# MoE token dispatch and gather: persistent semaphores for the Pool-queue DMAs, and expert token loads moved to the ScalarE queue

A Trainium2 kernel in raw Bass, reviewed for correctness before it was run.

## The reference

~~~python
import math
import jax, jax.numpy as jnp
from jax import lax
import numpy as np
D_MODEL = 1024
BATCH = 1
SEQ = 512
DEPTH = 2
HEAD_DIM = 64
MIX_WIDTH = D_MODEL
HG_WIDTH = MIX_WIDTH // 4
S5_WIDTH = MIX_WIDTH // 4
ATTN_WIDTH = MIX_WIDTH - HG_WIDTH - S5_WIDTH
HG_HEADS = HG_WIDTH // HEAD_DIM
HG_CHUNK = 16
ATTN_HEADS = ATTN_WIDTH // HEAD_DIM
KV_HEADS = 2
KV_WIDTH = KV_HEADS * HEAD_DIM
Q_BLOCK = 128
ROPE_THETA = 10000.0
GRID_W = 64
S5_CH_PER_GROUP = 16
S5_GROUPS = S5_WIDTH // S5_CH_PER_GROUP
S5_STATE = 64
N_EXPERT_GROUPS = 4
EXPERTS_PER_GROUP = 8
N_EXPERTS = N_EXPERT_GROUPS * EXPERTS_PER_GROUP
TOP_K_IN_GROUP = 2
EXPERT_FF = D_MODEL // 2
MOE_BLOCK = 128
NORM_EPS = 1e-6
IN_SPLITS = (HG_WIDTH, HG_WIDTH, HG_WIDTH, HG_WIDTH, HG_WIDTH, ATTN_WIDTH, KV_WIDTH, KV_WIDTH, S5_WIDTH)
IN_WIDTH = sum(IN_SPLITS)
IN_OFFSETS = tuple(sum(IN_SPLITS[:i + 1]) for i in range(len(IN_SPLITS) - 1))
kernel_name = "hybrid_hgrn2_gqa_s5_hmoe_encoder"
def rms_norm(x, g):
    xf = x.astype(jnp.float32)
    y = xf * lax.rsqrt(jnp.mean(xf * xf, axis=-1, keepdims=True) + NORM_EPS)
    return (y * g.astype(jnp.float32)).astype(x.dtype)
def split_heads(t, n_heads):
    B, S, _ = t.shape
    return t.reshape(B, S, n_heads, -1).transpose(0, 2, 1, 3)
def gla_chunkwise(q, k, v, log_f):
    B, H, S, dk = q.shape
    dv = v.shape[-1]
    n_chunks = S // HG_CHUNK
    rs = lambda t: t.reshape(B, H, n_chunks, HG_CHUNK, t.shape[-1])
    q, k, v, log_f = rs(q), rs(k), rs(v), rs(log_f)
    b = jnp.cumsum(log_f, axis=3)
    b_last = b[:, :, :, -1:, :]
    q_dec = q * jnp.exp(b)
    k_dec = k * jnp.exp(-b)
    scores = jnp.einsum('bhntd,bhnsd->bhnts', q_dec, k_dec)
    mask = jnp.tril(jnp.ones((HG_CHUNK, HG_CHUNK), dtype=bool))
    scores = jnp.where(mask, scores, 0.0)
    o_intra = jnp.einsum('bhnts,bhnsv->bhntv', scores, v)
    k_end = k * jnp.exp(b_last - b)
    chunk_kv = jnp.einsum('bhntd,bhntv->bhndv', k_end, v)
    chunk_decay = jnp.exp(b_last[:, :, :, 0, :])
    def step(state, inp):
        dec, kv = inp
        return dec[..., None] * state + kv, state
    _, s_start = lax.scan(step, jnp.zeros((B, H, dk, dv), jnp.float32),
                          (jnp.moveaxis(chunk_decay, 2, 0), jnp.moveaxis(chunk_kv, 2, 0)))
    s_start = jnp.moveaxis(s_start, 0, 2)
    o_inter = jnp.einsum('bhntd,bhndv->bhntv', q_dec, s_start)
    return (o_intra + o_inter).reshape(B, H, S, dv)
def hgrn2_mixer(q, i, g, zf, zb, lb, norm_g):
    B, S, _ = q.shape
    qh = split_heads(jax.nn.silu(q.astype(jnp.float32)), HG_HEADS)
    vh = split_heads(i.astype(jnp.float32), HG_HEADS)
    def log_forget(z, lbd):
        return jnp.logaddexp(jnp.log1p(-lbd) + jax.nn.log_sigmoid(z.astype(jnp.float32)), jnp.log(lbd))
    lf_f = split_heads(log_forget(zf, lb[0]), HG_HEADS)
    lf_b = split_heads(log_forget(zb, lb[1]), HG_HEADS)
    flip = lambda t: jnp.flip(t, axis=2)
    o_f = gla_chunkwise(qh, -jnp.expm1(lf_f), vh, lf_f)
    o_b = flip(gla_chunkwise(flip(qh), flip(-jnp.expm1(lf_b)), flip(vh), flip(lf_b)))
    o = (o_f + o_b).transpose(0, 2, 1, 3)
    gate = jax.nn.silu(g.astype(jnp.float32)).reshape(B, S, HG_HEADS, HEAD_DIM)
    o = rms_norm(o, norm_g) * gate
    return o.reshape(B, S, HG_WIDTH).astype(q.dtype)
def axial_rope_tables(S):
    rows_count = S // GRID_W
    rows = jnp.repeat(jnp.arange(rows_count, dtype=jnp.float32), GRID_W)
    cols = jnp.tile(jnp.arange(GRID_W, dtype=jnp.float32), rows_count)
    pairs = HEAD_DIM // 4
    freqs = jnp.power(jnp.float32(ROPE_THETA), -jnp.arange(pairs, dtype=jnp.float32) / pairs)
    ang = jnp.concatenate([rows[:, None] * freqs, cols[:, None] * freqs], axis=-1)
    return jnp.cos(ang), jnp.sin(ang)
def apply_rope(x, cos, sin):
    xf = x.astype(jnp.float32).reshape(*x.shape[:-1], HEAD_DIM // 2, 2)
    x0, x1 = xf[..., 0], xf[..., 1]
    c, s = cos[None, :, None, :], sin[None, :, None, :]
    return jnp.stack([x0 * c - x1 * s, x0 * s + x1 * c], axis=-1).reshape(x.shape)
def gqa_attention(q, k, v, q_gain, k_gain, cos, sin):
    B, S, _ = q.shape
    G = ATTN_HEADS // KV_HEADS
    qh = apply_rope(rms_norm(q.reshape(B, S, ATTN_HEADS, HEAD_DIM), q_gain), cos, sin)
    kh = apply_rope(rms_norm(k.reshape(B, S, KV_HEADS, HEAD_DIM), k_gain), cos, sin).transpose(0, 2, 1, 3)
    vh = v.reshape(B, S, KV_HEADS, HEAD_DIM).astype(jnp.float32).transpose(0, 2, 1, 3)
    n_blocks = S // Q_BLOCK
    qb = qh.reshape(B, n_blocks, Q_BLOCK, KV_HEADS, G, HEAD_DIM).transpose(1, 0, 3, 4, 2, 5)
    scale = HEAD_DIM ** -0.5
    def attend(q_blk):
        s = jnp.einsum('bkgqd,bksd->bkgqs', q_blk, kh) * scale
        p = jax.nn.softmax(s, axis=-1)
        return jnp.einsum('bkgqs,bksd->bkgqd', p, vh)
    o = lax.map(attend, qb)
    return o.transpose(1, 0, 4, 2, 3, 5).reshape(B, S, ATTN_WIDTH).astype(q.dtype)
def _linear_combine(left, right):
    a_l, b_l = left
    a_r, b_r = right
    return a_r * a_l, a_r * b_l + b_r
def s5_mixer(u, a_re, a_im, log_dt, b_re, b_im, c_re, c_im, d_skip, w_glu, b_glu):
    B, S, _ = u.shape
    uf = u.astype(jnp.float32)
    ug = uf.reshape(B, S, S5_GROUPS, S5_CH_PER_GROUP).astype(jnp.complex64)
    y = d_skip.astype(jnp.float32) * uf
    for d in range(2):
        lam = lax.complex(a_re[d].astype(jnp.float32), a_im[d].astype(jnp.float32))
        dt = jnp.exp(log_dt[d].astype(jnp.float32))[:, None]
        lam_bar = jnp.exp(lam * dt)
        b_mat = lax.complex(b_re[d].astype(jnp.float32), b_im[d].astype(jnp.float32))
        b_bar = ((lam_bar - 1.0) / lam)[..., None] * b_mat
        bu = jnp.einsum('bsgc,gpc->sbgp', ug, b_bar)
        a = jnp.broadcast_to(lam_bar[None, None], (S, 1, S5_GROUPS, S5_STATE))
        _, states = lax.associative_scan(_linear_combine, (a, bu), axis=0, reverse=(d == 1))
        c_mat = lax.complex(c_re[d].astype(jnp.float32), c_im[d].astype(jnp.float32))
        y = y + jnp.real(jnp.einsum('sbgp,gcp->bsgc', states, c_mat)).reshape(B, S, S5_WIDTH)
    z = jax.nn.gelu(y)
    out = z * jax.nn.sigmoid(z @ w_glu.astype(jnp.float32) + b_glu.astype(jnp.float32))
    return out.astype(u.dtype)
def hier_moe(h, w_rg, b_rg, w_re, b_re, w_gate, w_up, w_down):
    B, S, D = h.shape
    T = B * S
    hf = h.reshape(T, D)
    tok = jnp.arange(T, dtype=jnp.int32)
    g_logits = (hf @ w_rg + b_rg).astype(jnp.float32)
    g_prob = jax.nn.softmax(g_logits, axis=-1)
    g_sel = jnp.argmax(g_logits, axis=-1).astype(jnp.int32)
    p_group = g_prob[tok, g_sel]
    e_logits = (hf @ w_re + b_re).astype(jnp.float32).reshape(T, N_EXPERT_GROUPS, EXPERTS_PER_GROUP)
    top_val, top_idx = lax.top_k(e_logits[tok, g_sel], TOP_K_IN_GROUP)
    gate = p_group[:, None] * jax.nn.softmax(top_val, axis=-1)
    expert_id = g_sel[:, None] * EXPERTS_PER_GROUP + top_idx.astype(jnp.int32)
    n_assign = T * TOP_K_IN_GROUP
    flat_e = expert_id.reshape(n_assign)
    flat_w = gate.reshape(n_assign)
    flat_tok = jnp.repeat(tok, TOP_K_IN_GROUP)
    order = jnp.argsort(flat_e)
    sorted_e, sorted_tok, sorted_w = flat_e[order], flat_tok[order], flat_w[order]
    counts = jnp.bincount(flat_e, length=N_EXPERTS)
    padded = ((counts + MOE_BLOCK - 1) // MOE_BLOCK) * MOE_BLOCK
    starts = jnp.cumsum(counts) - counts
    pends = jnp.cumsum(padded)
    pstarts = pends - padded
    dest = pstarts[sorted_e] + (jnp.arange(n_assign, dtype=jnp.int32) - starts[sorted_e])
    n_blocks = -(-n_assign // MOE_BLOCK) + N_EXPERTS
    n_rows = n_blocks * MOE_BLOCK
    buf_tok = jnp.full((n_rows,), T, jnp.int32).at[dest].set(sorted_tok)
    buf_w = jnp.zeros((n_rows,), jnp.float32).at[dest].set(sorted_w)
    blk_e = jnp.minimum(jnp.searchsorted(pends, jnp.arange(n_blocks, dtype=jnp.int32) * MOE_BLOCK, side='right'),
                        N_EXPERTS - 1)
    x_pad = jnp.concatenate([hf, jnp.zeros((1, D), hf.dtype)], axis=0)
    def expert_block(args):
        rows, e = args
        xb = x_pad[rows]
        return (jax.nn.silu(xb @ w_gate[e]) * (xb @ w_up[e])) @ w_down[e]
    ys = lax.map(expert_block, (buf_tok.reshape(n_blocks, MOE_BLOCK), blk_e))
    ys = ys.reshape(n_rows, D) * buf_w[:, None].astype(ys.dtype)
    out = jax.ops.segment_sum(ys, buf_tok, num_segments=T + 1)[:T]
    return out.reshape(B, S, D)
def setup_inputs(seed: int = 0) -> dict:
    key = jax.random.key(seed)
    ks = jax.random.split(key, 32)
    f32 = jnp.float32
    nrm = lambda k, shape, scale: scale * jax.random.normal(k, shape, f32)
    L = DEPTH
    return {
        "x": nrm(ks[0], (BATCH, SEQ, D_MODEL), 1.0),
        "norm1_g": 1.0 + nrm(ks[1], (L, D_MODEL), 0.02),
        "w_in": nrm(ks[2], (L, D_MODEL, IN_WIDTH), D_MODEL ** -0.5),
        "hgrn_lower_bounds": nrm(ks[3], (L, 2, HG_WIDTH), 0.5),
        "hgrn_norm_g": 1.0 + nrm(ks[4], (L, HEAD_DIM), 0.02),
        "attn_q_norm_g": 1.0 + nrm(ks[5], (L, HEAD_DIM), 0.02),
        "attn_k_norm_g": 1.0 + nrm(ks[6], (L, HEAD_DIM), 0.02),
        "s5_a_re": -0.5 + nrm(ks[7], (L, 2, S5_GROUPS, S5_STATE), 0.01),
        "s5_a_im": jnp.pi * jnp.arange(S5_STATE, dtype=f32) + nrm(ks[8], (L, 2, S5_GROUPS, S5_STATE), 0.01),
        "s5_log_dt": jax.random.uniform(ks[9], (L, 2, S5_GROUPS), f32, math.log(1e-3), math.log(1e-1)),
        "s5_b_re": nrm(ks[10], (L, 2, S5_GROUPS, S5_STATE, S5_CH_PER_GROUP), (2 * S5_CH_PER_GROUP) ** -0.5),
        "s5_b_im": nrm(ks[11], (L, 2, S5_GROUPS, S5_STATE, S5_CH_PER_GROUP), (2 * S5_CH_PER_GROUP) ** -0.5),
        "s5_c_re": nrm(ks[12], (L, 2, S5_GROUPS, S5_CH_PER_GROUP, S5_STATE), 0.5),
        "s5_c_im": nrm(ks[13], (L, 2, S5_GROUPS, S5_CH_PER_GROUP, S5_STATE), 0.5),
        "s5_d": nrm(ks[14], (L, S5_WIDTH), 1.0),
        "s5_w_glu": nrm(ks[15], (L, S5_WIDTH, S5_WIDTH), S5_WIDTH ** -0.5),
        "s5_b_glu": nrm(ks[16], (L, S5_WIDTH), 0.01),
        "w_out": nrm(ks[17], (L, MIX_WIDTH, D_MODEL), MIX_WIDTH ** -0.5),
        "norm2_g": 1.0 + nrm(ks[18], (L, D_MODEL), 0.02),
        "router_group_w": nrm(ks[19], (L, D_MODEL, N_EXPERT_GROUPS), D_MODEL ** -0.5),
        "router_group_b": nrm(ks[20], (L, N_EXPERT_GROUPS), 0.01),
        "router_expert_w": nrm(ks[21], (L, D_MODEL, N_EXPERTS), D_MODEL ** -0.5),
        "router_expert_b": nrm(ks[22], (L, N_EXPERTS), 0.01),
        "expert_w_gate": nrm(ks[23], (L, N_EXPERTS, D_MODEL, EXPERT_FF), D_MODEL ** -0.5),
        "expert_w_up": nrm(ks[24], (L, N_EXPERTS, D_MODEL, EXPERT_FF), D_MODEL ** -0.5),
        "expert_w_down": nrm(ks[25], (L, N_EXPERTS, EXPERT_FF, D_MODEL), EXPERT_FF ** -0.5),
        "final_norm_g": 1.0 + nrm(ks[26], (D_MODEL,), 0.02),
    }
def reference(x, norm1_g, w_in, hgrn_lower_bounds, hgrn_norm_g, attn_q_norm_g, attn_k_norm_g,
              s5_a_re, s5_a_im, s5_log_dt, s5_b_re, s5_b_im, s5_c_re, s5_c_im, s5_d, s5_w_glu, s5_b_glu,
              w_out, norm2_g, router_group_w, router_group_b, router_expert_w, router_expert_b,
              expert_w_gate, expert_w_up, expert_w_down, final_norm_g):
    S = x.shape[1]
    cos, sin = axial_rope_tables(S)
    lb_all = jnp.cumsum(jax.nn.softmax(hgrn_lower_bounds.astype(jnp.float32), axis=0), axis=0)
    lb_all = lb_all - lb_all[0:1]
    for l in range(DEPTH):
        h = rms_norm(x, norm1_g[l])
        proj = h @ w_in[l]
        hg_q, hg_i, hg_g, hg_ff, hg_fb, a_q, a_k, a_v, s5_u = jnp.split(proj, IN_OFFSETS, axis=-1)
        o_a = hgrn2_mixer(hg_q, hg_i, hg_g, hg_ff, hg_fb, lb_all[l], hgrn_norm_g[l])
        o_b = gqa_attention(a_q, a_k, a_v, attn_q_norm_g[l], attn_k_norm_g[l], cos, sin)
        o_c = s5_mixer(s5_u, s5_a_re[l], s5_a_im[l], s5_log_dt[l], s5_b_re[l], s5_b_im[l],
                       s5_c_re[l], s5_c_im[l], s5_d[l], s5_w_glu[l], s5_b_glu[l])
        mixed = jnp.concatenate([o_a, o_b, o_c], axis=-1)
        x = x + (mixed @ w_out[l]).astype(x.dtype)
        h = rms_norm(x, norm2_g[l])
        x = x + hier_moe(h, router_group_w[l], router_group_b[l], router_expert_w[l], router_expert_b[l],
                         expert_w_gate[l], expert_w_up[l], expert_w_down[l]).astype(x.dtype)
    return rms_norm(x, final_norm_g)
_drawn_inputs = setup_inputs
def setup_inputs(seed=0):
    import zlib
    import numpy as np
    out = dict(_drawn_inputs(seed))
    spreads = {}
    factors = {'attn_q_norm_g': 4.516,
     'attn_k_norm_g': 8.0,
     's5_a_re': 8.0,
     's5_b_glu': 8.0,
     'router_group_b': 2.792,
     'final_norm_g': 2.8}
    for name, (base, spread) in spreads.items():
        noise = np.random.default_rng([zlib.crc32(name.encode()), seed]).standard_normal(out[name].shape)
        drawn = base * np.exp(spread * noise) if base else spread * noise
        out[name] = __import__('jax').numpy.asarray(drawn.astype(out[name].dtype))
    for name, factor in factors.items():
        out[name] = (out[name] * factor).astype(out[name].dtype)
    return out
~~~

## The kernel before

This version failed with a semaphore race:

~~~text
SemaphoreRace: Pool (I-4383) drains, which waits for semaphore $203 s_sct to reach 256, the software DGE's count for the DMAs it queued on it, but the semaphore is at 128 after being decremented or cleared without a dma_reset: on hardware Pool is still waiting (dma_reset the semaphore before clearing it).
~~~

Parts that the change does not touch are left out, as marked.

~~~python
from contextlib import ExitStack
import numpy as np
import concourse.bass as bass
from concourse import mybir
F32 = mybir.dt.float32
I32 = mybir.dt.int32
ALU = mybir.AluOpType
ACT = mybir.ActivationFunctionType
AX = mybir.AxisListType
P = 128
D = 1024
T = 512
L = 2
NB = T // P
KT = D // P
HD = 64
HG = 4
CH = 16
NCH = T // CH
CB = P // CH
QH = 8
G5 = 16
C5 = 16
DG = 2 * G5
SC = 8
NK = T // SC
NPOW = SC + 1
NE = 32
EG = 4
EPG = NE // EG
FF = 512
FT = FF // P
CAP = 64
NOVER = (2 * T) // CAP - 1
NROWS = (NE + NOVER) * CAP
RW = EG + NE
EPS = 1e-6
SCALE = HD ** -0.5
BIG = 1000.0
NEG = 1.0e30
TWO_PI = 2.0 * np.pi
ROUND = 12582912.0
# ... lines 43 to 48 left out
CONST, CONST_W = _cols([
# ... lines 50 to 53 left out
PACK, PACK_W = _cols([
# ... lines 55 to 59 left out
def trunk(nc, x_in, w_in, w_out, pack, s5p, gains, final_g, wg, wu, wd, consts, out):
    ctx = ExitStack()
    with ctx:
        def sb(name, shape, dt=F32):
            return ctx.enter_context(nc.sbuf_tensor(name, shape, dt))
        def sem(name):
            return ctx.enter_context(nc.semaphore(name))
        u_dram = nc.dram_tensor("u_scratch", (G5, C5, SC, NK), F32).ap()
        y_dram = nc.dram_tensor("y_scratch", (G5, C5, SC, NK), F32).ap()
        xbuf = nc.dram_tensor("dispatched_tokens", (NROWS, D), F32).ap()
        ybuf = nc.dram_tensor("expert_rows", (NROWS, D), F32).ap()
# ... lines 71 to 75 left out
        C = sb("consts_sb", [P, CONST_W])
# ... lines 77 to 95 left out
        Z = [tile(raw, 512 * i) for i in range(HG)]
# ... lines 97 to 148 left out
        rt = [qd[:, 160 * i:160 * i + 160] for i in range(12)]
        xg = [tile(raw, 1024 * i, 1024) for i in range(2)]
        xT = [raw[:, 2048 + 512 * i:2560 + 512 * i].rearrange("p (k c) -> p k c", k=KT) for i in range(2)]
        e_e = tile(raw, 3072)
# ... lines 153 to 156 left out
        pb = [ctx.enter_context(nc.psum_tensor(f"bank{i}", [P, 512], F32)) for i in range(8)]
        s_boot = sem("boot_loads")
        s_zero = sem("zero_tile")
        s_xz = sem("xbuf_zeroed")
        s_fin_g = sem("final_gain_loaded")
        s_fa = sem("final_act")
        s_fd = sem("final_dve")
        s_out = sem("out_stored")
        with nc.Block() as block:
            @block.sync
            def _(sp):
                sp.dma_start(C[:, :], consts).then_inc(s_boot, 16)
                sp.dma_start(x[:, :, :], x_in.rearrange("(b p) d -> p b d", p=P)).then_inc(s_boot, 16)
                sp.wait_ge(s_boot, 32)
                sp.wait_ge(s_zero, 1)
                for i in range(NROWS // CAP):
                    sp.dma_start(xbuf[CAP * i:CAP * i + CAP, :], hbuf[0:CAP, 0:D]).then_inc(s_xz, 16)
                for i in range(NE, NROWS // CAP):
                    sp.dma_start(ybuf[CAP * i:CAP * i + CAP, :], hbuf[0:CAP, 0:D]).then_inc(s_xz, 16)
                sp.wait_ge(s_xz, 16 * (NROWS // CAP + NOVER))
            @block.gpsimd
            def _(pool):
                nc.gpsimd.memset(hbuf[0:CAP, 0:D], 0.0).then_inc(s_zero, 1)
        nc.all_engine_barrier()
        names = dict(
            pack="parameters loaded", gain1="norm 1 gain row loaded", gain2="norm 2 gain row loaded",
            s5p="S5 parameters loaded", rstd="ACT: norm 1 scales", h="DVE: h rows of a block",
            pe="PE: h^T and projection groups", ev_d="DVE: groups evacuated", ev_a="ACT: groups evacuated",
            dve="DVE: own chain", act="ACT: own chain", pool="Pool: own chain",
            lb_e="ACT: lower bound exp", lb="DVE: lower bounds ready",
            sig_e="ACT: exp(-z) of a sigmoid job", sig_r="DVE: exp(-z) read", q_silu="DVE: silu(q) of a pair",
            q_copy="ACT: silu(q) copied to both halves", f_ready="DVE: forget gates of a head",
            f_split="Pool: scan operands of a head", head="DVE: decayed q, k of a head",
            r_sq="ACT: rope squares", r_y="DVE: rope gained tile", r_pe="PE: rope sums and swap",
            r_rs="ACT: rope rstd", r_done="DVE: rope tile done",
            ke_t="PE: k_end transposed", ke_e="ACT: k_end^T evacuated", hs_pe="PE: HGRN scores",
            hs_m="DVE: HGRN scores masked", vb="Pool: chunk-spread v", kv="PE: chunk k v of a block",
            kv_e="ACT: chunk k v evacuated", dec="Pool: decay rows", state="DVE: chunk states",
            ho="PE: HGRN outputs of a head", ho_b="ACT: backward output copied", ho_s="DVE: HGRN output of a pair",
            ho_q="ACT: HGRN squares", ho_m="PE: HGRN square sums", ho_r="ACT: HGRN rstd", o_a="DVE: o_a of a pair",
            k_dup="ACT: k^T halves duplicated", qk="PE: attention scores", mx="DVE: row maxima",
            ex="ACT: probabilities", pn="DVE: probabilities scaled", pt="PE: probabilities transposed",
            pt_e="ACT: transposed probabilities evacuated", pv="PE: attention output of a unit",
            o_b="ACT: o_b of a pair", u_out="u stored", u_in="u by chunk loaded",
            dt="ACT: S5 step sizes", ang="Pool: S5 angles", lam="ACT: S5 moduli, sines", den="Pool: S5 denominators",
            inv="DVE: S5 inverse denominators", bc="Pool: S5 Bt^T and Ct", tab="Pool: S5 rotations",
            kp="PE: S5 kernels of a bank", ke="S5 kernels evacuated", kdiag="DVE: S5 kernel diagonal",
            m5="S5 chunk matrix loaded", rho="Pool: S5 decay rows", bt="PE: Bt of a bank", bt_e="Bt evacuated",
            xin="PE: S5 chunk inputs of a quarter", rot="DVE: S5 inputs rotated", z="DVE: S5 scanned",
            zs="PE: S5 states swapped", xs="DVE: S5 states", y5="PE: S5 outputs", y5_e="S5 outputs evacuated",
            y_out="y stored", y_in="y loaded", ge="DVE: gelu argument", gx="ACT: gelu exp", z5="DVE: gelu",
            glu="PE: GLU products", glx="ACT: GLU exp", o_c="DVE: o_c of a tile",
            wo="PE: output projection groups", res="DVE: residual added", rstd2="ACT: norm 2 scales",
            h2="DVE: h rows", h2t="PE: h^T tiles", h2_d="DVE: h^T evacuated", h2_a="ACT: h^T evacuated",
            rl="PE: router logits", gs="DVE: group logits less maximum", gx2="ACT: group exp",
            sel="DVE: experts selected", sx="ACT: exp of the second's difference", cnt="PE: positions and counts",
            dest="DVE: destinations and weights", sct="tokens dispatched", xt="PE: expert tokens transposed",
            xt_e="ACT: expert tokens evacuated", gu="PE: gate and up", ee="ACT: exp(-gate)", er="DVE: exp(-gate) read",
            ec="DVE: expert chain", hid="DVE: hidden rows", ht="PE: hidden transposed", ht_e="DVE: hidden^T evacuated",
            dn="PE: down", ye="ACT: expert rows evacuated", stored="ACT: every expert row stored", gath="expert rows gathered",
            moe="DVE: MoE residual")
        s = {k: sem(f"s_{k}") for k in names}
        slot = [sem(f"slot{i}") for i in range(6)]
        xg_in = [sem(f"xg{i}") for i in range(2)]
        y_out = [sem(f"y_rows{i}_stored") for i in range(2)]
        def flat(ap):
            return ap.rearrange("p a b -> p (a b)")
        def linker(engine, semaphore):
            at = [0]
            def link(ins):
                at[0] += 1
                ins.then_inc(semaphore, 1)
                engine.wait_ge(semaphore, at[0])
            return link
        NG = KT + 18
        def wait_evacuated(engine, n):
            if n % 2 == 0:
                engine.wait_ge(s["ev_d"], n // 2 + 1)
            else:
                engine.wait_ge(s["ev_a"], n // 2 + 1)
        def weights(i):
            width = 512 if i < 4 else 256
            return ring[:, i, 0:8 * width].rearrange("p (k c) -> p k c", k=KT)
        w_o = [ring[:, 4 + i, :].rearrange("p (k c) -> p k c", k=KT) for i in range(2)]
# ... lines 241 to 243 left out
        LOADS = [1, 1, 1, 1, 2, 1]
        NU = QH * NB
        RTI = [12, 13, 20, 21, 8, 9, 10, 11]
# ... lines 247 to 253 left out
        def evac_views(n):
# ... lines 255 to 265 left out
            return target[n], bank[:, :]
        def sync_program(sp, layer):
            for i in range(5):
                width = 4096 if i < 4 else 2048
                sp.dma_start(ring[:, i, 0:width], w_in[layer, :, 4096 * i:4096 * i + width]).then_inc(slot[i], 16)
            wait_evacuated(sp, 24)
            wait_evacuated(sp, 25)
# ... lines 273 to 281 left out
            for i in range(2):
                sp.dma_start(ring[:, 4 + i, :], w_out[layer, i]).then_inc(slot[4 + i], 16)
            sp.dma_start(gB[:, :], gains[layer, 1]).then_inc(s["gain2"], 16)
            sp.wait_ge(s["ho"], HG)
            sp.dma_start(s5, s5p[layer]).then_inc(s["s5p"], 16)
            sp.wait_ge(s["kdiag"], 1)
            for t in range(SC):
                rows = slice(C5 * t, C5 * t + C5)
                sp.dma_start(M5[rows, :, C5 * t:P].rearrange("p g (i c) -> p g i c", c=C5),
                             Kf[:, :, 0:SC - t, :]).then_inc(s["m5"], 16)
                if t:
                    sp.dma_start(M5[rows, :, 0:C5 * t].rearrange("p g (i c) -> p g i c", c=C5),
                                 Kb[:, :, SC - 1 - t:SC - 1, :]).then_inc(s["m5"], 16)
            sp.wait_ge(s["y5_e"], 2)
# ... lines 296 to 298 left out
            for i in range(2):
                sp.dma_start(yT[i], y_dram[8 * i:8 * i + 8].rearrange("g c t k -> (g c) (t k)")).then_inc(s["y_in"], 16)
            first_e = sp.snap(layer * NE)
            second_e = sp.snap(layer * NE + 1)
            sp.dma_start(ring[:, 0, :], wg_f[first_e]).then_inc(slot[0], 16)
            sp.dma_start(ring[:, 1, :], wu_f[first_e]).then_inc(slot[1], 16)
# ... lines 305 to 308 left out
            sp.dma_start(ring[:, 5, :], wd_f[second_e]).then_inc(slot[5], 16)
            with sp.Fori(1, NE // 2) as j:
                for odd in range(2):
                    e = sp.snap(layer * NE + j * 2 + odd)
# ... lines 313 to 315 left out
                    sp.dma_start(ring[:, 3 * odd + 1, :], wu_f[e]).then_inc(slot[3 * odd + 1], 16)
                    sp.wait_ge(s["dn"], used)
                    sp.dma_start(ring[:, 3 * odd + 2, :], wd_f[e]).then_inc(slot[3 * odd + 2], 16)
            sp.wait_ge(s["dn"], NE)
            n_over = sp.value_load(over_i[0:1, NOVER:NOVER + 1], min_val=0, max_val=NOVER)
            with sp.If(n_over > 0):
                with sp.Fori(0, n_over) as i:
                    e_over = sp.value_load(over_i[0:1, bass.ds(i, 1)], min_val=0, max_val=NE - 1)
                    e = sp.snap(layer * NE + e_over)
                    used = sp.snap(i + NE)
                    sp.wait_ge(s["dn"], used)
                    sp.dma_start(ring[:, 0, :], wg_f[e]).then_inc(slot[0], 16)
                    sp.dma_start(ring[:, 1, :], wu_f[e]).then_inc(slot[1], 16)
                    sp.dma_start(ring[:, 2, :], wd_f[e]).then_inc(slot[2], 16)
        def tensor_program(pe, layer):
            mm, tr = nc.tensor.matmul, nc.tensor.transpose
            def rope(j):
# ... lines 333 to 337 left out
                pe.wait_ge(s["r_y"], j + 1)
                mm(pb[7][:, :], cst("rope_swap"), rope_x[j], start=True, stop=True).then_inc(s["r_pe"], 1)
            pe.wait_ge(s["h"], NB)
            for n in range(KT):
# ... lines 342 to 373 left out
            def hgrn_in(hh):
# ... lines 375 to 392 left out
                for b in range(NB):
# ... lines 394 to 397 left out
                    mm(pb[NB - 1 - b][HD:P, :].rearrange("p (c v) -> p c v", c=CB), kT[:, P * b + HD:P * b + P], rev,
                       start=True, stop=True).then_inc(s["kv"], 1)
            def hgrn_out(hh):
                pe.wait_ge(s["hs_m"], hh + 1)
# ... lines 402 to 428 left out
            for p in range(2):
                pe.wait_ge(s["ho_q"], p + 1)
                mm(pb[5 + p][:, :], cst("head_ones"), o_rs[p], start=True, stop=True).then_inc(s["ho_m"], 1)
            def scores(u):
                a, b = divmod(u, NB)
# ... lines 434 to 439 left out
                mm(pb[u % 2][:, :], aq[a // 2][r, P * b:P * b + P], k_dup[a // 4][r, :],
                   start=True, stop=True).then_inc(s["qk"], 1)
            def values(u):
                a, b = divmod(u, NB)
# ... lines 444 to 546 left out
            last.then_inc(s["cnt"], 1)
            def tokens(e, par, loads):
                free = pe.snap(e - 1) if not isinstance(e, int) or e >= 2 else None
                landed = pe.snap(loads * 16)
                pe.wait_ge(xg_in[par], landed)
                if free is not None:
                    pe.wait_ge(s["xt_e"], free)
                pe.wait_ge(s["dest"], 1)
                mm(pb[par][:, 0:CAP], xg[par][0:CAP, 0::KT], ident[0:CAP, 0:CAP], start=True, stop=True)
                for k in range(1, KT):
                    last = tr(pb[par][:, CAP * k:CAP * k + CAP], xg[par][0:CAP, k::KT], ident[0:CAP, 0:CAP])
                last.then_inc(s["xt"], 1)
            def gate_up(e, par, loads):
                done, free = pe.snap(e + 1), (pe.snap(e - 1) if not isinstance(e, int) or e >= 2 else None)
                lot = [pe.snap((LOADS[3 * par + i] + loads) * 16) for i in range(2)]
                pe.wait_ge(s["xt_e"], done)
                if free is not None:
                    pe.wait_ge(s["hid"], free)
                pe.wait_ge(slot[3 * par], lot[0])
                pe.wait_ge(slot[3 * par + 1], lot[1])
# ... lines 567 to 571 left out
            def hidden(e, par):
                done, free = pe.snap(e + 1), (pe.snap(e) if not isinstance(e, int) or e >= 1 else None)
                pe.wait_ge(s["hid"], done)
                if free is not None:
                    pe.wait_ge(s["ht_e"], free)
                pe.wait_ge(s["res"], 2 * NB)
                mm(pb[4][:, 0:CAP], hid[par][0:CAP, 0::FT], ident[0:CAP, 0:CAP], start=True, stop=True)
                for k in range(1, FT):
                    last = tr(pb[4][:, CAP * k:CAP * k + CAP], hid[par][0:CAP, k::FT], ident[0:CAP, 0:CAP])
                last.then_inc(s["ht"], 1)
            def down(e, par, loads):
                done, free = pe.snap(e + 1), (pe.snap(e - 1) if not isinstance(e, int) or e >= 2 else None)
                lot = pe.snap((LOADS[3 * par + 2] + loads) * 16)
                pe.wait_ge(s["ht_e"], done)
                if free is not None:
                    pe.wait_ge(s["ye"], free)
                pe.wait_ge(slot[3 * par + 2], lot)
                for k in range(FT):
                    mm(pb[5 + par][0:CAP, :], hidT[par][:, k, :], W_down[par][:, k, 0:512],
                       start=(k == 0), stop=(k == FT - 1))
                    last = mm(pb[5 + par][CAP:P, :], hidT[par][:, k, :], W_down[par][:, k, 512:1024],
                              start=(k == 0), stop=(k == FT - 1))
                last.then_inc(s["dn"], 1)
            tokens(0, 0, 1)
            gate_up(0, 0, 1)
# ... lines 597 to 613 left out
            down(NE - 1, 1, NE // 2)
            pe.wait_ge(s["ye"], NE)
            n_over = pe.value_load(over_i[0:1, NOVER:NOVER + 1], min_val=0, max_val=NOVER)
            with pe.If(n_over > 0):
# ... lines 618 to 622 left out
        def scalar_program(act, layer):
            A = nc.scalar.activation
            link = linker(act, s["act"])
            eps = cst("eps")
            act.dma_start(pk[:, :], pack[layer]).then_inc(s["pack"], 16)
            act.dma_start(gB[:, :], gains[layer, 0]).then_inc(s["gain1"], 16)
            def norm_scales(done):
                for b in range(NB):
# ... lines 631 to 736 left out
            for u in range(NU):
# ... lines 738 to 747 left out
                if u == 3:
# ... lines 749 to 752 left out
                    A(pv_cos, pv_rc, ACT.Sin).then_inc(s["lam"], 1)
                if u % (2 * NB) == 1 and u > 1:
                    pair = u // (2 * NB) - 1
                    act.wait_ge(s["pv"], 2 * NB * (pair + 1))
# ... lines 757 to 759 left out
            for q in range(8):
                act.wait_ge(s["kp"], q + 1)
                to = (Kf if q < 4 else Kb)[:, 4 * (q % 4):4 * (q % 4) + 4, :, :].rearrange("p g i c -> p (g i c)")
                A(to, pb[q][0:C5, :], ACT.Copy).then_inc(s["ke"], 1)
            act.wait_ge(s["m5"], 16 * (2 * SC - 1))
# ... lines 765 to 768 left out
            for i in range(2):
                A(flat(Y5[:, 8 * i:8 * i + 8, :]), pb[4 + i][:, :], ACT.Copy).then_inc(s["y5_e"], 1)
            for i in range(2):
                act.wait_ge(s["ge"], i + 1)
                A(gt[i], gt[i], ACT.Exp, scale=-2.0 * float(np.sqrt(2.0 / np.pi))).then_inc(s["gx"], 1)
            for i in range(2):
                act.wait_ge(s["glu"], i + 1)
                A(gt[i], pb[i][:, :], ACT.Exp, scale=-1.0, bias=small[:, 56 + i:57 + i]).then_inc(s["glx"], 1)
            act.wait_ge(s["res"], 2 * NB)
            act.wait_ge(s["o_c"], 2)
            norm_scales(s["rstd2"])
            for k in range(1, KT, 2):
                act.wait_ge(s["h2t"], k + 1)
                A(hT[:, k, :], pb[k][:, :], ACT.Copy).then_inc(s["h2_a"], 1)
            act.wait_ge(s["gs"], 1)
            A(rt[1][:, 0:16], rt[1][:, 0:16], ACT.Exp).then_inc(s["gx2"], 1)
            act.wait_ge(s["sel"], 1)
            A(small[:, 32:36], small[:, 28:32], ACT.Exp).then_inc(s["sx"], 1)
            def tokens(e, par):
                done, free = act.snap(e + 1), (act.snap(e - 1) if not isinstance(e, int) or e >= 2 else None)
                act.wait_ge(s["xt"], done)
                if free is not None:
                    act.wait_ge(s["gu"], free)
                A(flat(xT[par]), pb[par][:, :], ACT.Copy).then_inc(s["xt_e"], 1)
            def gate_exp(e, par):
                done, free = act.snap(e + 1), (act.snap(e) if not isinstance(e, int) or e >= 1 else None)
                act.wait_ge(s["gu"], done)
                if free is not None:
                    act.wait_ge(s["er"], free)
                A(e_e[0:CAP, :], pb[2 + par][0:CAP, :], ACT.Exp, scale=-1.0).then_inc(s["ee"], 1)
            def rows(e, par, before):
                done, stored = act.snap(e + 1), act.snap(before * 32)
                row = act.snap(e * CAP)
                act.wait_ge(s["dn"], done)
                act.wait_ge(y_out[par], stored)
                A(y_sb[par], pb[5 + par][:, :], ACT.Copy).then_inc(s["ye"], 1)
                act.wait_ge(s["ye"], done)
                for n in range(2):
                    act.dma_start(ybuf[bass.ds(row, CAP), 512 * n:512 * n + 512],
                                  y_sb[par][CAP * n:CAP * n + CAP, :]).then_inc(y_out[par], 16)
            tokens(0, 0)
            gate_exp(0, 0)
            tokens(1, 1)
            def pair(j):
                gate_exp(j * 2 + 1, 1)
                tokens(j * 2 + 2, 0)
                rows(j * 2, 0, j)
                gate_exp(j * 2 + 2, 0)
                tokens(j * 2 + 3, 1)
                rows(j * 2 + 1, 1, j)
            pair(0)
            with act.Fori(1, NE // 2 - 1) as j:
                pair(j)
            gate_exp(NE - 1, 1)
            rows(NE - 2, 0, NE // 2 - 1)
            rows(NE - 1, 1, NE // 2 - 1)
            n_over = act.value_load(over_i[0:1, NOVER:NOVER + 1], min_val=0, max_val=NOVER)
            all_even = act.snap((n_over + NE // 2) * 32)
            with act.If(n_over > 0):
                with act.Fori(0, n_over) as i:
                    tokens(i + NE, 0)
                    gate_exp(i + NE, 0)
                    rows(i + NE, 0, i + NE // 2)
            act.wait_ge(y_out[1], 32 * (NE // 2))
            act.wait_ge(y_out[0], all_even)
            A(small[:, 63:64], eps, ACT.Copy).then_inc(s["stored"], 1)
        (pv_dt, pv_lr, pv_r, pv_rc, pv_rho, pv_rho8, pv_sin, pv_cos, pv_fr, pv_fi) = ss
        def vector_program(dve, layer):
            V = nc.vector
            TS, TT, STT = V.tensor_scalar, V.tensor_tensor, V.scalar_tensor_tensor
            link = linker(dve, s["dve"])
            def h_rows(scale_sem, done):
                dve.wait_ge(scale_sem, 1)
                for b in range(NB):
                    STT(out=h[:, b, :], in0=x[:, b, :], scalar=small[:, 40 + b:41 + b], in1=gB[:, :],
                        op0=ALU.mult, op1=ALU.mult).then_inc(done, 1)
            def evacuate(n):
                dve.wait_ge(s["pe"], n + 1)
                to, of = evac_views(n)
# ... lines 848 to 877 left out
            def gate_chain(hh):
# ... lines 879 to 900 left out
                if hh == 0:
                    dve.wait_ge(s["pe"], NG if False else KT + 1)
                link(TT(k_dec[hh], ht_k, ht_R, ALU.mult))
                TT(k_end[hh].rearrange("p (c t) -> p c t", t=CH), k_dec[hh].rearrange("p (c t) -> p c t", t=CH),
# ... lines 905 to 908 left out
            def rope_gain(j):
                dve.wait_ge(s["r_sq"], j + 1)
                TS(rope_x[j], rope_x[j], pcol("k_g" if j == 0 else "q_g"), None, ALU.mult).then_inc(s["r_y"], 1)
            def rope_turn(j):
                dve.wait_ge(s["r_pe"], j + 1)
# ... lines 914 to 1056 left out
            def v3(i, n):
                return rt[i][:, 0:NB * n].rearrange("p (b e) -> p b e", b=NB)
            def bc(ap, n):
                return ap[:, :, None].broadcast_to([P, NB, n])
            def per_block(ap, n):
                return ap[:, None, :].broadcast_to([P, NB, n])
            logits = v3(0, RW)
# ... lines 1064 to 1076 left out
            first_of(g_hot, g_log, col[0], cst("group_id"), EG)
            grp = lambda ap: ap.rearrange("p b (g e) -> p b g e", g=EG)
            for b in range(NB):
                link(TT(e_in[:, b, :].rearrange("p (g e) -> p g e", g=EG), e_log[:, b, :].rearrange("p (g e) -> p g e", g=EG),
# ... lines 1081 to 1093 left out
            dve.wait_ge(s["gx2"], 1)
            link(V.tensor_reduce(out=col[3], in_=g_rel, axis=AX.X, op=ALU.add))
            link(V.reciprocal(col[3], col[3]))
            dve.wait_ge(s["sx"], 1)
# ... lines 1098 to 1107 left out
            link(TT(many, cnt[:, :, None].broadcast_to([P, NE, 7]), cst("chunk_end")[:, None, :].broadcast_to([P, NE, 7]),
                    ALU.is_gt))
            link(V.tensor_reduce(out=ext, in_=many, axis=AX.X, op=ALU.add))
            link(V.tensor_tensor_scan(out=run, data0=cst("ones")[:, 0:NE], data1=ext, initial=0.0,
                                      op0=ALU.mult, op1=ALU.add))
# ... lines 1113 to 1120 left out
            for j, hot in enumerate((hot1, hot2)):
                link(TT(pos, far, hot, ALU.mult))
                link(V.tensor_reduce(out=col[5 + j], in_=pos, axis=AX.X, op=ALU.add))
                link(V.tensor_copy(dest_i[:, NB * j:NB * j + NB], col[5 + j]))
            over = qd[:, 1760 - 0:1760 + 0 + 224]
            wide = hbuf[:, 4096:4096 + NOVER * NE].rearrange("p (i e) -> p i e", i=NOVER)
            link(TT(wide, run[:, None, :].broadcast_to([P, NOVER, NE]),
                    cst("over_id")[:, :, None].broadcast_to([P, NOVER, NE]), ALU.is_le))
            link(V.tensor_reduce(out=rt[9][:, 100:100 + NOVER], in_=wide, axis=AX.X, op=ALU.add))
            link(TS(rt[9][:, 100:100 + NOVER], rt[9][:, 100:100 + NOVER], float(NE - 1), None, ALU.min))
            link(V.tensor_copy(over_i[:, 0:NOVER], rt[9][:, 100:100 + NOVER]))
            V.tensor_copy(over_i[:, NOVER:NOVER + 1], run[:, NE - 1:NE]).then_inc(s["dest"], 1)
            def hidden_rows(e, par):
                done, free = dve.snap(e + 1), (dve.snap(e - 1) if not isinstance(e, int) or e >= 2 else None)
                steps = [dve.snap(e * 3 + 1 + i) for i in range(3)]
                dve.wait_ge(s["ee"], done)
                if free is not None:
                    dve.wait_ge(s["ht"], free)
                top, bottom = pb[2 + par][0:CAP, :], pb[2 + par][CAP:P, :]
                TS(e_s[0:CAP, :], e_e[0:CAP, :], 1.0, None, ALU.add).then_inc(s["ec"], 1)
# ... lines 1141 to 1147 left out
            def hidden_t(e, par):
                done, free = dve.snap(e + 1), (dve.snap(e - 1) if not isinstance(e, int) or e >= 2 else None)
                dve.wait_ge(s["ht"], done)
                if free is not None:
                    dve.wait_ge(s["dn"], free)
                V.tensor_copy(flat(hidT[par]), pb[4][:, 0:FT * CAP]).then_inc(s["ht_e"], 1)
            hidden_rows(0, 0)
            def pair(j):
                hidden_t(j * 2, 0)
                hidden_rows(j * 2 + 1, 1)
                hidden_t(j * 2 + 1, 1)
                hidden_rows(j * 2 + 2, 0)
            pair(0)
            with dve.Fori(1, NE // 2 - 1) as j:
                pair(j)
            hidden_t(NE - 2, 0)
            hidden_rows(NE - 1, 1)
            hidden_t(NE - 1, 1)
            dve.wait_ge(s["dn"], NE)
            n_over = dve.value_load(over_i[0:1, NOVER:NOVER + 1], min_val=0, max_val=NOVER)
            with dve.If(n_over > 0):
                with dve.Fori(0, n_over) as i:
                    hidden_rows(i + NE, 0)
                    hidden_t(i + NE, 0)
            dve.wait_ge(s["gath"], 16 * 2 * NB)
            for j in range(2):
                for b in range(NB):
                    i = NB * j + b
                    if j:
                        dve.wait_ge(s["moe"], b + 1)
                    STT(out=x[:, b, :], in0=hbuf[:, D * i:D * i + D], scalar=gate_w[:, i:i + 1], in1=x[:, b, :],
                        op0=ALU.mult, op1=ALU.add).then_inc(s["moe"], 1)
        def pool_program(pool, layer):
            G = nc.gpsimd
            TS, TT = G.tensor_scalar, G.tensor_tensor
            link = linker(pool, s["pool"])
            for hh in range(HG):
                pool.wait_ge(s["f_ready"], hh + 1)
                if hh:
                    pool.wait_ge(s["head"], hh)
                link(TT(ht_d1, ht_f, cst("chunk_start"), ALU.mult))
                TT(ht_d0, ht_f, ht_d1, ALU.subtract).then_inc(s["f_split"], 1)
            wait_evacuated(pool, 22)
# ... lines 1191 to 1282 left out
            link(TT(pv_fi, pv_fi, pv_rc, ALU.mult))
            d3 = lambda ap: ap.rearrange("p (d c) -> p d c", d=DG)
            b_re, b_im, c_re, c_im = (d3(sp(n)) for n in ("b_re", "b_im", "c_re", "c_im"))
            fr, fi = (a[:, :, None].broadcast_to([P, DG, C5]) for a in (pv_fr, pv_fi))
# ... lines 1287 to 1292 left out
            link(TT(b_im, q0, q2, ALU.add))
            w2 = lambda ap: ap.rearrange("p i d -> p (i d)")
            for to, a_, b_, sub in ((A1, ("is_re", Wr), ("is_im", Wi), False), (A2, ("is_im", Wr), ("is_re", Wi), True),
                                    (A3, ("is_re", Wr), ("is_im", Wi), True), (A4, ("is_im", Wr), ("is_re", Wi), False)):
                t = s_tmp[:, 0:NPOW * DG]
                link(TS(w2(to), w2(a_[1]), cst(a_[0]), None, ALU.mult))
                link(TS(t, w2(b_[1]), cst(b_[0]), None, ALU.mult))
                link(TT(w2(to), w2(to), t, ALU.subtract if sub else ALU.add))
            link(TS(w2(A4), w2(A4), -1.0, None, ALU.mult))
            for d in range(2):
                dg = slice(G5 * d, G5 * d + G5)
                def times(to, i0, n, down_, pr, pi, vr, vi, tmp_):
                    for k, (pwr, val) in enumerate(((pr, vr), (pi, vi))):
                        w = pwr[:, i0:i0 + n, dg]
                        if down_:
                            w = w[:, ::-1, :]
                        w = w.rearrange("p i d -> p d i")[:, :, :, None].broadcast_to([P, G5, n, C5])
                        v = val[:, dg, :][:, :, None, :].broadcast_to([P, G5, n, C5])
                        link(TT(tmp_ if k else to, w, v, ALU.mult))
                    return TT(to, to, tmp_, ALU.add)
                t8 = s_tmp[:, 0:G5 * SC * C5].rearrange("p (d i c) -> p d i c", d=G5, i=SC)
                t9 = s_tmp[:, 0:G5 * NPOW * C5].rearrange("p (d i c) -> p d i c", d=G5, i=NPOW)
                link(times(BtT[:, dg, :, :], 0, SC, d == 0, A1, A2, b_re, b_im, t8))
                times(Ct[:, dg, :, :], 0, NPOW, d == 1, A3, A4, c_re, c_im, t9).then_inc(s["bc"], 1)
                pool.wait_ge(s["bc"], d + 1)
            pool.wait_ge(s["m5"], 16 * (2 * SC - 1))
            link(G.tensor_copy(rho, pv_rho8[:, :, None].broadcast_to([P, DG, NK])))
            G.memset(rho[:, :, 0], 0.0).then_inc(s["rho"], 1)
            pool.wait_ge(s["dest"], 1)
            for i in range(2 * NB):
                G.indirect_dma_start(out=xbuf, out_offset=bass.IndirectOffsetOnAxis(ap=dest_i[:, i:i + 1], axis=0),
                                     in_=h[:, i % NB, :], in_offset=None).then_inc(s["sct"], 16)
            pool.wait_ge(s["sct"], 16 * 2 * NB)
            def load_tokens(e, par):
                row = pool.snap(e * CAP)
                free = pool.snap(e - 1) if not isinstance(e, int) or e >= 2 else None
                if free is not None:
                    pool.wait_ge(s["xt"], free)
                pool.dma_start(xg[par][0:CAP, :], xbuf[bass.ds(row, CAP), :]).then_inc(xg_in[par], 16)
            load_tokens(0, 0)
            load_tokens(1, 1)
            with pool.Fori(1, NE // 2) as j:
                load_tokens(j * 2, 0)
                load_tokens(j * 2 + 1, 1)
            pool.wait_ge(s["dn"], NE)
            n_over = pool.value_load(over_i[0:1, NOVER:NOVER + 1], min_val=0, max_val=NOVER)
            with pool.If(n_over > 0):
                with pool.Fori(0, n_over) as i:
                    load_tokens(i + NE, 0)
            pool.wait_ge(s["stored"], 1)
            for i in range(2 * NB):
                G.indirect_dma_start(out=hbuf[:, D * i:D * i + D], out_offset=None, in_=ybuf,
                                     in_offset=bass.IndirectOffsetOnAxis(ap=dest_i[:, i:i + 1], axis=0)).then_inc(s["gath"], 16)
        with nc.Fori(0, L) as layer:
            with nc.Block() as block:
                @block.sync
                def _(sp):
                    sync_program(sp, layer)
                @block.tensor
                def _(pe):
                    tensor_program(pe, layer)
                @block.scalar
                def _(act):
                    scalar_program(act, layer)
                @block.vector
                def _(dve):
                    vector_program(dve, layer)
                @block.gpsimd
                def _(pool):
                    pool_program(pool, layer)
            numbers = [q.num for q in [*s.values(), *slot, *xg_in, *y_out]]
            assert max(numbers) - min(numbers) + 1 == len(numbers)
            nc.multi_engine_barrier(list(nc.engines), sems_to_clear=range(min(numbers), max(numbers) + 1))
        with nc.Block() as block:
# ... lines 1367 to 1374 left out
            def _(act):
                A = nc.scalar.activation
# ... lines 1377 to 1388 left out
TURN = (6.28125, float(np.float32(TWO_PI - 6.28125)), float(TWO_PI - 6.28125 - np.float32(TWO_PI - 6.28125)))
PI_DOWN = 3.1415925
def constants():
# ... lines 1392 to 1418 left out
    put("chunk_end", np.arange(1, 8)[None, :] * CAP)
    put("over_id", np.arange(NOVER)[None, :])
    put("is_re", p < HD)
    put("is_im", p >= HD)
# ... lines 1423 to 1425 left out
def kernel(**inputs):
    import concourse.bacc as bacc
    from concourse.bass_utils import run_bass_kernel_spmd
    a = {k: np.asarray(v) for k, v in inputs.items()}
# ... lines 1430 to 1433 left out
    order = [z, np.concatenate([np.arange(0, 256), np.arange(1792, 2048)]), np.arange(1280, 1792),
             np.concatenate([np.arange(512, 768), np.arange(256, 512)]), np.arange(2048, 2304)]
    w_in = f(np.concatenate([w[..., o].transpose(0, 2, 1, 3).reshape(L, P, -1) for o in order], axis=2))
    w_out = f(a["w_out"].reshape(L, KT, P, 2, 512).transpose(0, 3, 2, 1, 4).reshape(L, 2, P, 4096))
    pack = np.zeros((L, P, PACK_W), np.float32)
# ... lines 1439 to 1474 left out
    args = [nc.dram_tensor(name, v.shape, F32, kind="ExternalInput").ap() for name, v in arrays.items()]
    out = nc.dram_tensor("out", (T, D), F32, kind="ExternalOutput").ap()
# ... lines 1477 to 1480 left out
~~~

## The change

The per-layer barrier clears a contiguous range of semaphores, and the software DGE on Pool keeps a running count for every semaphore its DMAs increment. The change takes the scatter and gather semaphores out of that range and lets them grow across layers, with waits computed as `layer * PER_LAYER + PER_LAYER`. The expert token loads, whose `xg_in` semaphores are still cleared, move from Pool to the ScalarE hardware queue. There each load of experts 2 to 31 is issued two experts ahead, as soon as the PE has transposed the tile it replaces.

~~~diff
--- before.py
+++ after.py
@@ -177,8 +177,11 @@
             @block.gpsimd
             def _(pool):
                 nc.gpsimd.memset(hbuf[0:CAP, 0:D], 0.0).then_inc(s_zero, 1)
         nc.all_engine_barrier()
+        s_dispatched = sem("tokens_dispatched")
+        s_gathered = sem("expert_rows_gathered")
+        PER_LAYER = 16 * 2 * NB
         names = dict(
             pack="parameters loaded", gain1="norm 1 gain row loaded", gain2="norm 2 gain row loaded",
             s5p="S5 parameters loaded", rstd="ACT: norm 1 scales", h="DVE: h rows of a block",
             pe="PE: h^T and projection groups", ev_d="DVE: groups evacuated", ev_a="ACT: groups evacuated",
@@ -209,12 +212,12 @@
             wo="PE: output projection groups", res="DVE: residual added", rstd2="ACT: norm 2 scales",
             h2="DVE: h rows", h2t="PE: h^T tiles", h2_d="DVE: h^T evacuated", h2_a="ACT: h^T evacuated",
             rl="PE: router logits", gs="DVE: group logits less maximum", gx2="ACT: group exp",
             sel="DVE: experts selected", sx="ACT: exp of the second's difference", cnt="PE: positions and counts",
-            dest="DVE: destinations and weights", sct="tokens dispatched", xt="PE: expert tokens transposed",
+            dest="DVE: destinations and weights", xt="PE: expert tokens transposed",
             xt_e="ACT: expert tokens evacuated", gu="PE: gate and up", ee="ACT: exp(-gate)", er="DVE: exp(-gate) read",
             ec="DVE: expert chain", hid="DVE: hidden rows", ht="PE: hidden transposed", ht_e="DVE: hidden^T evacuated",
-            dn="PE: down", ye="ACT: expert rows evacuated", stored="ACT: every expert row stored", gath="expert rows gathered",
+            dn="PE: down", ye="ACT: expert rows evacuated", stored="ACT: every expert row stored",
             moe="DVE: MoE residual")
         s = {k: sem(f"s_{k}") for k in names}
         slot = [sem(f"slot{i}") for i in range(6)]
         xg_in = [sem(f"xg{i}") for i in range(2)]
@@ -783,11 +786,16 @@
             act.wait_ge(s["gs"], 1)
             A(rt[1][:, 0:16], rt[1][:, 0:16], ACT.Exp).then_inc(s["gx2"], 1)
             act.wait_ge(s["sel"], 1)
             A(small[:, 32:36], small[:, 28:32], ACT.Exp).then_inc(s["sx"], 1)
-            def tokens(e, par):
+            def load_tokens(e, par):
+                row = act.snap(e * CAP)
+                act.dma_start(xg[par][0:CAP, :], xbuf[bass.ds(row, CAP), :]).then_inc(xg_in[par], 16)
+            def tokens(e, par, ahead=True):
                 done, free = act.snap(e + 1), (act.snap(e - 1) if not isinstance(e, int) or e >= 2 else None)
                 act.wait_ge(s["xt"], done)
+                if ahead:
+                    load_tokens(e + 2, par)
                 if free is not None:
                     act.wait_ge(s["gu"], free)
                 A(flat(xT[par]), pb[par][:, :], ACT.Copy).then_inc(s["xt_e"], 1)
             def gate_exp(e, par):
@@ -805,8 +813,12 @@
                 act.wait_ge(s["ye"], done)
                 for n in range(2):
                     act.dma_start(ybuf[bass.ds(row, CAP), 512 * n:512 * n + 512],
                                   y_sb[par][CAP * n:CAP * n + CAP, :]).then_inc(y_out[par], 16)
+            dispatched = act.snap(layer * PER_LAYER + PER_LAYER)
+            act.wait_ge(s_dispatched, dispatched)
+            load_tokens(0, 0)
+            load_tokens(1, 1)
             tokens(0, 0)
             gate_exp(0, 0)
             tokens(1, 1)
             def pair(j):
@@ -816,18 +828,25 @@
                 gate_exp(j * 2 + 2, 0)
                 tokens(j * 2 + 3, 1)
                 rows(j * 2 + 1, 1, j)
             pair(0)
-            with act.Fori(1, NE // 2 - 1) as j:
+            with act.Fori(1, NE // 2 - 2) as j:
                 pair(j)
+            gate_exp(NE - 3, 1)
+            tokens(NE - 2, 0, ahead=False)
+            rows(NE - 4, 0, NE // 2 - 2)
+            gate_exp(NE - 2, 0)
+            tokens(NE - 1, 1, ahead=False)
+            rows(NE - 3, 1, NE // 2 - 2)
             gate_exp(NE - 1, 1)
             rows(NE - 2, 0, NE // 2 - 1)
             rows(NE - 1, 1, NE // 2 - 1)
             n_over = act.value_load(over_i[0:1, NOVER:NOVER + 1], min_val=0, max_val=NOVER)
             all_even = act.snap((n_over + NE // 2) * 32)
             with act.If(n_over > 0):
                 with act.Fori(0, n_over) as i:
-                    tokens(i + NE, 0)
+                    load_tokens(i + NE, 0)
+                    tokens(i + NE, 0, ahead=False)
                     gate_exp(i + NE, 0)
                     rows(i + NE, 0, i + NE // 2)
             act.wait_ge(y_out[1], 32 * (NE // 2))
             act.wait_ge(y_out[0], all_even)
@@ -1168,9 +1187,10 @@
             with dve.If(n_over > 0):
                 with dve.Fori(0, n_over) as i:
                     hidden_rows(i + NE, 0)
                     hidden_t(i + NE, 0)
-            dve.wait_ge(s["gath"], 16 * 2 * NB)
+            gathered = dve.snap(layer * PER_LAYER + PER_LAYER)
+            dve.wait_ge(s_gathered, gathered)
             for j in range(2):
                 for b in range(NB):
                     i = NB * j + b
                     if j:
@@ -1320,30 +1340,13 @@
             G.memset(rho[:, :, 0], 0.0).then_inc(s["rho"], 1)
             pool.wait_ge(s["dest"], 1)
             for i in range(2 * NB):
                 G.indirect_dma_start(out=xbuf, out_offset=bass.IndirectOffsetOnAxis(ap=dest_i[:, i:i + 1], axis=0),
-                                     in_=h[:, i % NB, :], in_offset=None).then_inc(s["sct"], 16)
-            pool.wait_ge(s["sct"], 16 * 2 * NB)
-            def load_tokens(e, par):
-                row = pool.snap(e * CAP)
-                free = pool.snap(e - 1) if not isinstance(e, int) or e >= 2 else None
-                if free is not None:
-                    pool.wait_ge(s["xt"], free)
-                pool.dma_start(xg[par][0:CAP, :], xbuf[bass.ds(row, CAP), :]).then_inc(xg_in[par], 16)
-            load_tokens(0, 0)
-            load_tokens(1, 1)
-            with pool.Fori(1, NE // 2) as j:
-                load_tokens(j * 2, 0)
-                load_tokens(j * 2 + 1, 1)
-            pool.wait_ge(s["dn"], NE)
-            n_over = pool.value_load(over_i[0:1, NOVER:NOVER + 1], min_val=0, max_val=NOVER)
-            with pool.If(n_over > 0):
-                with pool.Fori(0, n_over) as i:
-                    load_tokens(i + NE, 0)
+                                     in_=h[:, i % NB, :], in_offset=None).then_inc(s_dispatched, 16)
             pool.wait_ge(s["stored"], 1)
             for i in range(2 * NB):
                 G.indirect_dma_start(out=hbuf[:, D * i:D * i + D], out_offset=None, in_=ybuf,
-                                     in_offset=bass.IndirectOffsetOnAxis(ap=dest_i[:, i:i + 1], axis=0)).then_inc(s["gath"], 16)
+                                     in_offset=bass.IndirectOffsetOnAxis(ap=dest_i[:, i:i + 1], axis=0)).then_inc(s_gathered, 16)
         with nc.Fori(0, L) as layer:
             with nc.Block() as block:
                 @block.sync
                 def _(sp):
~~~

## The check

The check is the build for the chip, then a run in the instruction-level simulator with its race detector on. The run must end, and the outputs must be finite and agree with the reference within bounds. The ways it can end:

A. it passes
B. a data race: two accesses to the same memory (SBUF, PSUM or DRAM) that nothing orders, a PSUM bank conflict among them
C. a semaphore race: a wait that different increments can meet, or an increment or clear that is not ordered with a wait and can change what the wait sees
D. deadlock or hang: instructions wait on each other for ever, whether the build finds the cycle, the simulator stops, or the run times out
E. NaN or inf turns up in an output or on the way
F. wrong values: finite, but they differ from the reference by more than the check allows
G. a read of memory that was never written or still holds another tile's data, or an access out of bounds
H. the build refuses the kernel: no space, an operand or instruction that the hardware rules do not allow, or a check of the builder such as low-precision accumulation
I. the chip stops the program with an error

## The review, before the run

**The reported fault.** The software DGE expected 256 on a semaphore that had been cleared between layers. `s_dispatched` and `s_gathered` are now created before `s` and are absent from `numbers`, so the barrier does not clear them. Each layer adds 8 × 16 = 128, giving 128 and then 256, which matches the DGE's running count. The names `sct` and `gath` left the dictionary, so `s`, `slot`, `xg_in` and `y_out` are still allocated consecutively and the contiguity assert holds. Two semaphores went and two came, so the total is unchanged. The third Pool user, `xg_in`, now receives only `act.dma_start` increments. No other Pool DMA is visible, and the old report named `s_sct`, which fits it being the first one queued.

**Waits on the persistent semaphores.** ACT waits for 128 in layer 0 and 256 in layer 1; DVE does the same on `s_gathered`. Each value needs every DMA issued so far, so no partial set can satisfy it. The layer barrier separates one layer's wait from the next layer's increments.

**Load counts.** `load_tokens(0,0)` and `(1,1)` open. `tokens(0)` and `tokens(1)` load 2 and 3, and `pair(0)` loads 4 and 5. `Fori(1, NE // 2 - 2)` runs j = 1..13 and loads 6..31. `tokens(30)` and `tokens(31)` use `ahead=False`. That is 16 loads per parity, the same totals the Pool loop produced, so the PE's `loads * 16` still fits.

**Unrolled tail.** The loop ends with `gate_exp(28)`, `tokens(29)`, `rows(27)`. The tail then runs `gate_exp(29)`, `tokens(30)`, `rows(28,0,14)`, `gate_exp(30)`, `tokens(31)`, `rows(29,1,14)`, which is exactly `pair(14)`. `rows(30)` and `rows(31)` keep 15. No expert is skipped or repeated, and the `before * 32` arguments are right.

**Reuse of `xg`.** Load e+2 follows `act.wait_ge(s["xt"], done)` with `done` = e+1, the same threshold Pool used. For overflow, the first load follows `xt >= 31`. Each later one follows ACT's wait on the previous overflow tile's transposes, which is stricter than the old `e - 1`. Only one load per `xg_in` is in flight at a time.

**Deadlock.** PE `tokens(e+2)` already needs `xt_e >= e+1`. ACT issues load e+2 before the evacuation that supplies that count, so no new cycle appears. ACT's wait on dispatch comes after it has issued `gx2` and `sx`, which DVE needs for `dest`. In the overflow branch ACT reaches its load after `rows(31)`, and the PE waits on `ye >= NE` first.

**DRAM and `hbuf` ordering.** Scatter into `xbuf` is ordered before the loads by `act.wait_ge(s_dispatched, dispatched)`. Pool no longer waits for the scatter or for `dn` itself. However, `pool.wait_ge(s["stored"], 1)` carries both through ACT, which waited for dispatch and for every `dn`. The gather may therefore overwrite `hbuf` and read `ybuf`. The full completion count is the ordering that matters; the Trainium skill page "DMA: Bandwidth & Descriptors" says a shared queue is not a substitute.

**Build.** Dynamic DRAM offsets on ACT DMAs already exist in `rows`, and `layer` already feeds ACT. One extra row value per `tokens` and one `dispatched` register are modest. A leftover use of `s["sct"]` or `s["gath"]` in an omitted line would break the build, but none is visible.

**Uninitialised reads.** `xbuf` is zeroed before the layers, so padding rows are finite.

**Least trust.** The code after the second layer's Pool drain: the final norm block and the comparison itself. The earlier report is a layer-1 state (count 256, value 128), so most of both layers had executed, but nothing shows that the values were ever compared. Attention gains of 4.5 and 8 make the softmax sharp, and a near tie in the router could flip an expert. With fp32 throughout, that is a small risk. The dispatch change itself leaves the arithmetic untouched.

Chances: A 66%, B 6%, C 7%, D 4%, E 2%, F 10%, G 2%, H 2%, I 1%.

Forecast: A.

## The result

The version passed the check.

## Why

**What the earlier run decides.** The report says Pool's drain waits for `s_sct` to reach 256, "the software DGE's count for the DMAs it queued on it", while the semaphore stands at 128. One layer queues 2 × NB = 8 scatters, each adding 16, which is 128. The count ran across both layers while `sems_to_clear` took the semaphore back to 0. `s_dispatched` and `s_gathered` are created outside `s`, so `numbers` does not hold them and the barrier never clears them. Both now reach 128 and then 256, together with the count.

**The third Pool-fed semaphore.** In the version before, Pool also fed `xg_in`, which `numbers` still holds. Those loads are now `act.dma_start(...)`, so no Pool DMA among the printed lines increments a cleared semaphore. Rescuing only `sct` and `gath` would have left `xg_in` in the reported pattern: at least 16 loads × 16 = 256 per layer and parity, cleared between layers. That variant was not run.

**Waits on growing semaphores.** `layer * PER_LAYER + PER_LAYER` gives 128 and then 256, so each wait needs every DMA queued so far. A constant 128 would have been met at once in the second layer. ACT could then have loaded `xbuf` rows and DVE read `hbuf` before that layer's DMAs had landed.

**Load counts.** `load_tokens(0, 0)` and `(1, 1)` open, `tokens(0)` and `tokens(1)` bring 2 and 3, and `pair(0)` brings 4 and 5. Trips j = 1..13 bring 6 to 31, so each parity gets 16 loads. The unrolled tail is `pair(14)` with `ahead=False`. Had the loop kept `NE // 2 - 1`, `pair(14)` would have loaded 32 and 33. The stray increment on `xg_in[0]` could meet an overflow wait early.

**Reuse of `xg`.** Load e+2 follows `act.wait_ge(s["xt"], done)` with `done` = e+1, so tile e has been transposed. In overflow every tile uses parity 0. `load_tokens(i + NE, 0)` comes after the previous trip's `tokens`, which waited for that tile's transposes. The old Pool threshold `e - 1` did not cover this: for e = 33 it asked for 32, which counts tiles 0 to 31 and leaves tile 32, in the same buffer, uncounted.

**No new cycle.** PE's `tokens(e+2)` already waits for `xt_e` ≥ e+1. ACT issues load e+2 before the copy that raises `xt_e` to e+1. The wait on `s_dispatched` comes after ACT's increment of `s["sx"]`. Placed before it, it would have hung: ACT would wait for the scatter, Pool for `dest`, and DVE for `sx`.

**Pool's dropped waits.** `pool.wait_ge(s["stored"], 1)` now carries them. ACT raises `stored` only after the dispatch wait, every `dn` wait in `rows`, and both `y_out` waits. Without that wait the gather could have read `ybuf` before it was written.

**Not settled.** Nothing shown says whether `n_over` exceeded 0, so the overflow branch may not have run. Part of the PE schedule is among the lines left out.

## On a chip

No run on a chip is shown. A near tie in the router logits could select another expert there; the simulator pass does not exclude that. The order of the DMAs rests on full completion counts, which the DMA page names as the point where all data has landed.

## The review in hindsight

The forecast was right. Two steps decided it. The first was that the new semaphores are "absent from `numbers`" and so reach 128 and then 256 with the DGE's count. The second was asking which other semaphores Pool feeds: "The third Pool user, `xg_in`, now receives only `act.dma_start` increments." The deadlock argument, that ACT issues load e+2 before the evacuation that supplies PE's count, also closed the main risk of moving the loads onto an in-order engine.

One inference rests on more than the two numbers it names. From 256 against 128 the review concluded that "most of both layers had executed". The numbers show that sixteen scatters had been queued, so the second layer's scatter was reached. They do not by themselves place Pool's drain. `pool_program` prints no drain after its scatters, so a drain after the second layer's expert stage is likely, but the message does not show it.

The review called the overflow reuse "stricter than the old `e - 1`". It could have gone further: the old threshold, worked out for e = 33, did not cover tile 32, the buffer's previous user.

## What to carry to other kernels

When a semaphore fed by Pool-queue DMAs may not be cleared between loop trips, list every semaphore those DMAs increment, not only the one in the report. This kernel let two grow, with waits that grow with the trip, and moved the third's DMAs to another queue; the message also names a dma_reset before the clear, which was not tried here. When loads move onto an engine that also does compute, check that the engine waits, ahead of each load, for nothing that needs that load's consumer (here loads 2 to 31 are issued before the increment that their consumer already waits for), and recount the loads of the unrolled first and last trips.
